# A change to a kernel

A Trainium2 kernel in Tile. Each change is traced through the code before it is run; then its result is given, and at the end why.

## The inputs

From the reference program:

~~~python
D_MODEL = 1024
BATCH = 1
SEQ = 512
DEPTH = 1
D_MIX = 2 * D_MODEL
D_ML = D_MIX // 2
N_ML_HEADS = 4
ML_HEAD_DIM = D_ML // N_ML_HEADS
QK_CONV = 4
ML_CHUNK = 128
D_CV = D_MIX - D_ML
CV_KERNEL = 31
N_IN = 2 * D_ML + D_ML + D_ML + 2 * N_ML_HEADS + 2 * D_CV
D_FF = ((8 * D_MODEL // 3 + 127) // 128) * 128
FFN_KERNEL = 3
N_MOD = 6
EPS = 1e-6
kernel_name = "hymba_style_mlstm_conformer_convffn_block"
_drawn_inputs = setup_inputs
def setup_inputs(seed: int = 0) -> dict:
    key = jax.random.key(seed)
    ks = jax.random.split(key, 24)
    def nrm(k, shape, scale):
        return jax.random.normal(k, shape, jnp.float32) * scale
    def gain(k, shape):
        return 1.0 + nrm(k, shape, 0.05)
    Ly = DEPTH
    fbias = jnp.linspace(3.0, 6.0, N_ML_HEADS, dtype=jnp.float32)[None, :] + nrm(ks[9], (Ly, N_ML_HEADS), 0.1)
    return {
        "x": nrm(ks[0], (BATCH, SEQ, D_MODEL), 1.0),
        "c": nrm(ks[1], (BATCH, D_MODEL), 1.0),
        "ada_w": nrm(ks[2], (Ly, D_MODEL, N_MOD * D_MODEL), 0.5 * D_MODEL ** -0.5),
        "ada_b": nrm(ks[3], (Ly, N_MOD * D_MODEL), 0.02),
        "mix_pre_g": gain(ks[4], (Ly, D_MODEL)),
        "mix_post_g": gain(ks[5], (Ly, D_MODEL)),
        "w_in": nrm(ks[6], (Ly, D_MODEL, N_IN), D_MODEL ** -0.5),
        "qk_conv_w": nrm(ks[7], (Ly, QK_CONV, 2 * D_ML), QK_CONV ** -0.5),
        "qk_conv_b": nrm(ks[8], (Ly, 2 * D_ML), 0.02),
        "igate_b": nrm(ks[10], (Ly, N_ML_HEADS), 0.1),
        "fgate_b": fbias,
        "ml_norm_g": gain(ks[11], (Ly, D_ML)),
        "cv_dw_w": nrm(ks[12], (Ly, CV_KERNEL, D_CV), CV_KERNEL ** -0.5),
        "cv_dw_b": nrm(ks[13], (Ly, D_CV), 0.02),
        "cv_ln_g": gain(ks[14], (Ly, D_CV)),
        "cv_ln_b": nrm(ks[15], (Ly, D_CV), 0.02),
        "w_out": nrm(ks[16], (Ly, D_MIX, D_MODEL), D_MIX ** -0.5),
        "ffn_pre_g": gain(ks[17], (Ly, D_MODEL)),
        "ffn_post_g": gain(ks[18], (Ly, D_MODEL)),
        "ffn_up": nrm(ks[19], (Ly, D_MODEL, 2 * D_FF), D_MODEL ** -0.5),
        "ffn_conv_w": nrm(ks[20], (Ly, FFN_KERNEL, 2 * D_FF), FFN_KERNEL ** -0.5),
        "ffn_conv_b": nrm(ks[21], (Ly, 2 * D_FF), 0.02),
        "ffn_down": nrm(ks[22], (Ly, D_FF, D_MODEL), D_FF ** -0.5),
    }
def setup_inputs(seed=0):
    import zlib
    import numpy as np
    out = dict(_drawn_inputs(seed))
    spreads = {}
    factors = {'mix_pre_g': 3.764,
     'mix_post_g': 3.507,
     'qk_conv_b': 64.0,
     'igate_b': 200.0,
     'ml_norm_g': 5.96,
     'cv_dw_b': 6.54,
     'cv_ln_g': 4.35,
     'cv_ln_b': 22.314,
     'ffn_pre_g': 3.004,
     'ffn_post_g': 3.99,
     'ffn_conv_b': 7.391}
    for name, (base, spread) in spreads.items():
        noise = np.random.default_rng([zlib.crc32(name.encode()), seed]).standard_normal(out[name].shape)
        drawn = base * np.exp(spread * noise) if base else spread * noise
        out[name] = __import__('jax').numpy.asarray(drawn.astype(out[name].dtype))
    for name, factor in factors.items():
        out[name] = (out[name] * factor).astype(out[name].dtype)
    return out
~~~

## The kernel

This version passes the check below. Parts that the changes do not touch are left out, as marked.

~~~python
from contextlib import ExitStack, contextmanager
import numpy as np
import concourse.bass as bass
import concourse.tile as tile
from concourse import mybir
from concourse._compat import with_exitstack
from concourse.masks import make_identity
F32 = mybir.dt.float32
F32R = mybir.dt.float32r
BF16 = mybir.dt.bfloat16
AF = mybir.ActivationFunctionType
ALU = mybir.AluOpType
PSUM = bass.MemoryType.PSUM
P = 128
D = 1024
T = 512
KT = D // P
NT = T // P
# ... lines 19 to 23 left out
LATER = 100000
EPS = 1e-6
SLOTS = 36
# ... lines 27 to 45 left out
PAIRS = 3
@with_exitstack
def decoder_layer(ctx, tc, w_glu0, x, c, adaT, vecs, w_glu, w_qko, w_v0, w_vo, w_mq, w_out, w_up, w_down, out):
    nc = tc.nc
    V, S, G, PE = nc.vector, nc.scalar, nc.gpsimd, nc.tensor
    const = ctx.enter_context(tc.tile_pool(name="const", bufs=1))
    slots = ctx.enter_context(tc.tile_pool(name="slots", bufs=SLOTS))
# ... lines 53 to 55 left out
    upool = ctx.enter_context(tc.tile_pool(name="upool", bufs=1))
    dram = ctx.enter_context(tc.tile_pool(name="dram", bufs=1, space=bass.MemoryType.DRAM))
    adas = ctx.enter_context(tc.tile_pool(name="adas", bufs=ADAS))
    small = ctx.enter_context(tc.tile_pool(name="small", bufs=6))
    psum = ctx.enter_context(tc.tile_pool(name="psum", bufs=1, space=PSUM))
    early_pool = tc.tile_pool(name="early", bufs=2)
    early_raws = early_pool.__enter__()
    @contextmanager
    def in_order():
# ... lines 65 to 69 left out
        for ins in traced[a:]:
            if ins.engine in (V.engine, S.engine, G.engine):
                if ins.engine in last:
                    tc.add_manual_dep(ins, last[ins.engine].name, mybir.DependencyInfo(mybir.DependencyClass.NoSync, mybir.DependencyReason.DATA),
                                      reason="program order")
                last[ins.engine] = ins
    def slot(name, dt=F32):
        return slots.tile([P, T], dt, tag="t", name=name)
# ... lines 78 to 82 left out
    def mmbank(name):
        return psum.tile([P, T], F32, tag="mm", bufs=4, name=name)
    def atbank(name):
        return psum.tile([P, T], F32, tag="at", bufs=2, name=name)
# ... lines 87 to 91 left out
    ident = const.tile([P, P], F32, name="ident")
    make_identity(nc, ident)
    ones = const.tile([P, P], F32, name="ones")
    V.memset(ones, 1.0)
    tri = const.tile([P, P], F32, name="tri")
    G.affine_select(out=tri, in_=ones, pattern=[[1, P]], compare_op=ALU.is_ge, fill=0.0, base=0, channel_multiplier=-1)
    cmask = const.tile([P, P], F32, name="cmask")
    V.memset(cmask, 0.0)
    G.affine_select(out=cmask, in_=cmask, pattern=[[1, P]], compare_op=ALU.is_ge, fill=1e30, base=0, channel_multiplier=-1)
    zero = const.tile([P, 1], F32, name="zero")
    V.memset(zero, 0.0)
    mhalf = const.tile([P, NT], F32, name="mhalf")
    V.memset(mhalf, -0.5)
    vec = const.tile([P, NVEC], F32, name="vec")
    cb = const.tile([P, D], F32, name="cb")
    crow = slots.tile([P, T], F32, tag="t", name="crow"), slots.tile([P, T], F32, tag="t", name="crow")
    for hf in range(2):
        nc.sync.dma_start(crow[hf][:1, :], c[hf * T : (hf + 1) * T].rearrange("(a n) -> a n", a=1))
    xn = [[slot(f"xn{tt}_{hf}") for hf in range(2)] for tt in range(NT)]
    def x_load(tts):
        for tt in tts:
# ... lines 113 to 119 left out
    def vcols(name, i, n):
        a = VEC[name][0] + i
        return vec[:, a : a + n]
    first_silu = const.tile([P, 1], F32, name="first_silu")
    S.activation(first_silu, zero, AF.Silu)
    for hf in range(2):
        S.activation(crow[hf][:1, :], crow[hf][:1, :], AF.Silu)
        PE.matmul(cps[:, hf * T : (hf + 1) * T], ones[:1, :], crow[hf][:1, :], start=True, stop=True)
    x_load(range(2, NT))
    mod = const.tile([P, 48], F32, name="mod")
# ... lines 130 to 135 stand in the diff
        else:
            r = adas.tile([P, D], F32, tag="ada", name=f"ada_{i}")
        load = nc.scalar.dma_start(r, adaT[i // 2][:, (i % 2) * D : (i % 2 + 1) * D])
        if load_behind is not None:
            tc.add_manual_dep(load.ins, load_behind.ins.name, mybir.DependencyInfo(mybir.DependencyClass.NoSync, mybir.DependencyReason.DATA),
                              reason="order on ScalarE")
        junk = small.tile([P, D], BF16, tag="junk", bufs=1, name=f"junk_{i}")
        t = V.scalar_tensor_tensor(out=junk, in0=r, scalar=1.0, in1=cb, op0=ALU.mult, op1=ALU.mult, accum_out=mod[:, i : i + 1])
        tc.add_manual_dep(t.ins, behind.ins.name, mybir.DependencyInfo(mybir.DependencyClass.NoSync, mybir.DependencyReason.DATA),
# ... lines 145 to 157 stand in the diff
        r = raws.tile([P, 2048], F32, tag="raw", name=name)
        nc.sync.dma_start(r[:, :n], view)
        return [w_split(r[:, a : min(a + T, n)], f"{name}_{a}", pool, tag, eng) for a in range(0, n, T)]
    def blk(pieces, b):
        hi, lo = pieces[b // 4]
        a = (b % 4) * P
        return hi[:, a : a + P], lo[:, a : a + P]
    def mm3(ps, a, b, start, stop, again=False):
        for i, (l, r) in enumerate(((a[0], b[0]), (a[0], b[1]), (a[1], b[0]))):
            PE.matmul(ps, l, r, start=start and i == 0, stop=stop and i == 2, skip_group_check=again)
    def colsum(acc, n, name, bank=atbank):
        ps = bank(name)
# ... lines 170 to 172 left out
    def bcast(col, n, name, bank=atbank):
        ps = bank(name)
# ... lines 175 to 177 left out
    def rms_part(ps, n, scale, name):
        m = n // P
        t = small.tile([P, NT], F32, tag="rt", name=f"{name}_t")
        V.tensor_scalar(out=t[:, :m], in0=ps[:, :m], scalar1=scale, scalar2=EPS, op0=ALU.mult, op1=ALU.add)
        r = small.tile([P, NT], F32, tag="rr", name=f"{name}_r")
        G.tensor_tensor(out=r[:, :m], in0=t[:, :m], in1=mhalf[:, :m], op=ALU.pow)
# ... lines 184 to 186 left out
    def first_load(k):
# ... lines 188 to 190 left out
        first.append(r)
# ... lines 192 to 195 left out
    xT_ps = [mmbank(f"xT{j}") if j < 4 else atbank(f"xT{j}") for j in range(KT)]
    def x_scale(tt, xs):
        for hf in range(2):
            if hf or tt == NT - 1:
                S.activation(xn[tt][hf], xn[tt][hf], AF.Identity, scale=xs[:, 1:])
            else:
                V.tensor_scalar(out=xn[tt][hf], in0=xn[tt][hf], scalar1=xs[:, 1:], scalar2=None, op0=ALU.mult)
# ... lines 203 to 205 left out
        for _ in range(n):
# ... lines 207 to 210 left out
    xjunks = [slot(f"xjunk{hf}") for hf in range(2)]
    keep_busy(WARM[0])
    for tt in range(NT):
        xsq = small.tile([P, 2], F32, tag="adap", name=f"xsq{tt}")
        V.scalar_tensor_tensor(out=xjunks[1], in0=xn[tt][1], scalar=1.0, in1=xn[tt][1], op0=ALU.mult, op1=ALU.mult, accum_out=xsq[:, 1:])
        S.activation(xjunks[0], xn[tt][0], AF.Square, accum_out=xsq[:, :1])
        xs = small.tile([P, 2], F32, tag="gsk", name=f"xs{tt}")
        if tt == NT - 1:
            V.tensor_scalar(out=xs[:, :1], in0=xsq[:, :1], scalar1=xsq[:, 1:], scalar2=D * EPS, op0=ALU.add, op1=ALU.add)
# ... lines 220 to 222 left out
        if tt < NT - 1:
            V.tensor_scalar(out=xs[:, :1], in0=xsq[:, :1], scalar1=xsq[:, 1:], scalar2=D * EPS, op0=ALU.add, op1=ALU.add)
        G.tensor_tensor(out=xs[:, 1:], in0=xs[:, :1], in1=mhalf[:, :1], op=ALU.pow)
        xss.append(xs)
    x_scale(NT - 1, xss[-1])
    bp1 = const.tile([P, KT], F32, name="bp1")
    G.tensor_scalar(out=bp1, in0=vcols("ada_b", 0, 2 * KT).rearrange("p (j two) -> p j two", two=2)[:, :, 0], scalar1=1.0, scalar2=None,
                    op0=ALU.add)
    g32 = const.tile([P, KT], F32, name="g32")
    G.tensor_scalar(out=g32, in0=vcols("mix_pre_g", 0, KT), scalar1=RD, scalar2=None, op0=ALU.mult)
    xr = [slot(f"xr{j}") for j in range(KT)]
    def x_out(j, eng):
# ... lines 235 to 238 left out
    def u_tiles(name):
        hi = upool.tile([P, KT, T], F32R, tag="uh", name=f"{name}h")
        lo = upool.tile([P, KT, T], F32R, tag="ul", name=f"{name}l")
        return hi, lo, [(hi[:, j, :], lo[:, j, :]) for j in range(KT)]
    _, _, u = u_tiles("u")
    def make_u(j, src, n, gs, sh, rb, hi, lo, name):
        t = slots.tile([P, T], F32, tag="t", name=f"{name}t")[:, :n]
        V.scalar_tensor_tensor(out=t, in0=src, scalar=gs, in1=rb, op0=ALU.mult, op1=ALU.mult)
        S.activation(hi, t, AF.Identity, bias=sh)
        V.scalar_tensor_tensor(out=lo, in0=t, scalar=sh, in1=hi.bitcast(F32), op0=ALU.add, op1=ALU.subtract)
    glu_ps = {}
    G0 = 6
# ... lines 251 to 254 left out
    def part_sum(k, i):
        if i == 0:
            parts[k] = small.tile([P, 2], F32, tag="adap", name=f"adap{k}"), small.tile([P, 2], F32, tag="gsk", name=f"gsk{k}")
        part = parts[k][0]
        junk = small.tile([P, D], BF16, tag="junk", bufs=1, name=f"junk{k}_{i}")
        V.scalar_tensor_tensor(out=junk, in0=first[k][:, i * D : (i + 1) * D], scalar=1.0, in1=cps, op0=ALU.mult, op1=ALU.mult,
                               accum_out=part[:, i : i + 1])
    def part_gains(k):
        part, gsk = parts[k]
        V.tensor_scalar(out=gsk[:, :1], in0=part[:, :1], scalar1=bp1[:, k : k + 1], scalar2=g32[:, k : k + 1], op0=ALU.add, op1=ALU.mult)
        V.tensor_scalar(out=gsk[:, 1:], in0=part[:, 1:], scalar1=vcol("ada_b", 2 * k + 1), scalar2=None, op0=ALU.add)
    parts = {}
    rows0 = {}
    def w_rows(k):
        rows0[k] = adas.tile([P, D], F32, tag="ada", name=f"wglu0_{k}")
        nc.sync.dma_start(rows0[k][:, : G0 * P], w_glu0[k])
    def w_part(k, a, n):
        wk.append(w_split(rows0[k][:, a : a + n], f"wglu0_{k}_{a}"))
    def glu_pass(ps, i, p):
        a, b = ((0, 0), (1, 0), (0, 1))[p]
        PE.matmul(ps, blk(wk, i)[a], u[k][b], start=k == 0 and p == 0, stop=k == KT - 1 and p == 1)
    for k in range(KT):
# ... lines 277 to 286 left out
        hi, lo = u[k]
        if k == 0:
# ... lines 289 to 292 left out
            sc, sh = parts[k][1][:, :1], parts[k][1][:, 1:]
            S.activation(hi, xT_ps[0], AF.Identity, scale=sc, bias=sh)
# ... lines 295 to 297 left out
            V.tensor_scalar(out=xr[0], in0=xT_ps[0], scalar1=sc, scalar2=sh, op0=ALU.mult, op1=ALU.add)
            G.tensor_tensor(out=lo, in0=xr[k], in1=hi.bitcast(F32), op=ALU.subtract)
            w_part(k, T, (G0 - 4) * P)
# ... lines 301 to 314 left out
            for p in range(3):
                for i in range(4, G0):
                    glu_pass(banks0[i], i, p)
        else:
# ... lines 319 to 322 left out
            w_part(k, T, (G0 - 4) * P)
# ... lines 324 to 326 left out
            sc, sh = parts[k][1][:, :1], parts[k][1][:, 1:]
            S.activation(hi, xr[k], AF.Identity, scale=sc, bias=sh)
            S.activation(xr[k], xr[k], AF.Identity, scale=sc, bias=sh)
            (V if k == KT - 1 else G).tensor_tensor(out=lo, in0=xr[k], in1=hi.bitcast(F32), op=ALU.subtract)
            if k < KT - 1:
                for p in range(3):
                    for i, ps in enumerate(banks0):
                        glu_pass(ps, i, p)
            else:
                for i, ps in enumerate(banks0):
                    glu_pass(ps, i, 0)
                for i, ps in enumerate(banks0):
                    glu_pass(ps, i, 2)
                    glu_pass(ps, i, 1)
# ... lines 341 to 346 stand in the diff
        glu_ps[i // 2, i % 2] = ps
    cspool.__exit__(None, None, None)
    early_pool.__exit__(None, None, None)
    vpool = ctx.enter_context(tc.tile_pool(name="vpool", bufs=2))
    cvs = ctx.enter_context(tc.tile_pool(name="cvs", bufs=CVS))
    cvpool.append(ctx.enter_context(tc.tile_pool(name="cvpool", bufs=2, space=PSUM)))
    cvx = [None] * KT
    gts = []
    mixq = {q: dram.tile([P, PAIRS * T], F32, tag=f"mixq{q}", name=f"mixq{q}") for q in range(1, 5)}
# ... lines 356 to 361 stand in the diff
        t = gts[i]
        S.activation(t, glu_ps[i, 1], AF.Tanh, scale=0.5)
        V.scalar_tensor_tensor(out=t, in0=t, scalar=1.0, in1=glu_ps[i, 0], op0=ALU.add, op1=ALU.mult)
        cvx[i] = t
    def proj(ps, pieces, off):
        for k in range(KT):
            mm3(ps, blk(pieces, off + k), u[k], k == 0, k == KT - 1)
    for i in range(G0 // 2):
# ... lines 370 to 377 stand in the diff
            glu_ps[i, half] = ps
        glu_gate(i)
    vs = [None] * H
    gz = const.tile([P, NT, 2 * H], F32, name="gz")
    GB = 2 * H
    def v_tile(h):
# ... lines 384 to 386 left out
    def make_v0():
# ... lines 388 to 394 left out
        banks = [mmbank(f"v0_{tt}") for tt in range(NT)]
        for tt, ps in enumerate(banks):
            ts = slice(tt * P, (tt + 1) * P)
            for k in range(KT):
                mm3(ps[:, :n], (u[k][0][:, ts], u[k][1][:, ts]), wv[k], k == 0, k == KT - 1)
            V.tensor_tensor(out=gz[:, tt, :], in0=ps[:, DH : DH + GB], in1=vcols("gate_b", 0, GB), op=ALU.add)
            S.activation(vs[0][tt][:, :DH], ps[:, :DH], AF.Copy)
    def part_of(two, tt):
        return two[tt // 2][:, (tt % 2) * DH : (tt % 2 + 1) * DH]
    def make_vo(h):
        w = [z for q in range(2) for z in w_load(w_vo[h - 1, q], f"wvo{h}_{q}")]
        v_tile(h)
        gate = [slot(f"so{h}_{i}") for i in range(2)]
        heads[h][3].extend(gate)
        def some(tt, ps, ks):
            ts = slice(tt * P, (tt + 1) * P)
            for k in ks:
                mm3(ps, (u[k][0][:, ts], u[k][1][:, ts]), w[k], k == 0, k == KT - 1, True)
        def values_out(tt, ps):
            S.activation(vs[h][tt][:, :DH], ps[:, :DH], AF.Copy)
            S.activation(part_of(gate, tt), ps[:, DH:], AF.Tanh, scale=0.5)
        for tt in range(NT if h < H - 1 else 2):
            ps = mmbank(f"vo{h}_{tt}")
# ... lines 418 to 420 left out
        if h == H - 1:
            both = [mmbank(f"vo{h}_{tt}") for tt in (2, 3)]
# ... lines 423 to 430 left out
    def conv4(ps, i, name):
        t = slot(f"{name}c")
        w = lambda tap: vcol("qk_conv_w", tap * 16 + i)
        S.activation(t, ps, AF.Identity, bias=vcol("qk_conv_b", i), scale=w(3))
        for d in range(1, 4):
            last_e[0] = V.scalar_tensor_tensor(out=t[:, d:], in0=ps[:, : T - d], scalar=w(3 - d), in1=t[:, d:], op0=ALU.mult, op1=ALU.add)
        S.activation(t, t, AF.Silu)
        return t
    hy = [None] * (2 * KT)
    heads = {}
    def head_load(h):
        pieces = []
        for part in range(2 if h else 3):
            pieces += w_load(w_qko[(2 * h + 1 if h else 0) + part], f"wqko{h}_{part}")
        heads[h] = (pieces, [], [], [])
    def head_proj(h, i):
        pieces, qs, ks, so = heads[h]
        ps = mmbank(f"qko{h}_{i}")
        proj(ps, pieces, i * KT)
        e = 2 * h + i % 2
        if i < 2:
            qs.append(conv4(ps, e, f"q{h}_{i}"))
        elif i < 4:
            ks.append(conv4(ps, 8 + e, f"k{h}_{i}"))
        else:
            t = slot(f"so{h}_{i}")
            S.activation(t, ps, AF.Tanh, scale=0.5)
            so.append(t)
    last_lo = [None]
    last_e = [None]
# ... lines 461 to 492 stand in the diff
        hi, lo = home
        S.activation(hi, src, AF.Copy)
        minus(lo, src, hi.bitcast(F32))
        for n, q in enumerate(which):
            left[p][f"s{q}"] = hi, lo, n * HT
    @contextmanager
    def urgent():
        tc.cur_priority -= LATER
        yield
        tc.cur_priority += LATER
    def attention(h):
        _, qs, ks, so = heads[h]
        for cc in range(NT):
            n = NS[cc]
            sp = atbank(f"s{h}_{cc}")
            for d in range(2):
                PE.matmul(sp[:, :n], ks[d][:, cc * P : (cc + 1) * P], qs[d][:, cc * P :], start=d == 0, stop=d == 1)
            last_e[0] = V.scalar_tensor_tensor(out=E[h][cc], in0=sp[:, :n], scalar=DH**-0.5, in1=E[h][cc], op0=ALU.mult, op1=ALU.mult)
# ... lines 511 to 514 left out
        hn = [slot(f"hn{h}_{i}") for i in range(2)]
        for tt in range(NT):
            o = atbank(f"o{h}_{tt}")
# ... lines 518 to 523 left out
            S.activation(hv, o[:, :DH], AF.Copy)
            S.activation(junk, hv, AF.Square, accum_out=ssq[:, tt : tt + 1])
            if h and tt % 2:
                V.scalar_tensor_tensor(out=hn[tt // 2], in0=so[tt // 2], scalar=1.0, in1=hn[tt // 2], op0=ALU.add, op1=ALU.mult)
# ... lines 528 to 531 left out
        V.tensor_tensor(out=dm, in0=dm, in1=em[:, :, h], op=ALU.max)
        V.reciprocal(rd, dm)
        V.scalar_tensor_tensor(out=ssq, in0=ssq, scalar=1.0 / DH, in1=rd, op0=ALU.mult, op1=ALU.mult)
        V.tensor_tensor(out=ssq, in0=ssq, in1=rd, op=ALU.mult)
        G.tensor_scalar(out=ssq, in0=ssq, scalar1=EPS, scalar2=None, op0=ALU.add)
        last_fac[0] = G.tensor_tensor(out=fac, in0=ssq, in1=mhalf, op=ALU.pow)
        if h == H - 1:
            V.tensor_tensor(out=fac, in0=fac, in1=rd, op=ALU.mult)
        for tt in range(NT):
            hv = hn[tt // 2][:, (tt % 2) * DH : (tt % 2 + 1) * DH]
            if h == H - 1:
                S.activation(hv, hv, AF.Copy, scale=fac[:, tt : tt + 1])
# ... lines 544 to 568 stand in the diff
    fa, fe, fu, fl, fr, lf = (g16(f"g_{i}") for i in ("fa", "fe", "fu", "fl", "fr", "lf"))
    S.activation(fa, fpre, AF.Abs)
    S.activation(fe, fa, AF.Exp, scale=-1.0)
    V.tensor_scalar(out=fu, in0=fe, scalar1=1.0, scalar2=None, op0=ALU.add)
    S.activation(fl, fu, AF.Ln)
    V.reciprocal(fr, fu)
    V.scalar_tensor_tensor(out=fa, in0=fu, scalar=-1.0, in1=fe, op0=ALU.add, op1=ALU.subtract)
    V.tensor_tensor(out=fr, in0=fr, in1=fa, op=ALU.mult)
    V.tensor_tensor(out=fl, in0=fl, in1=fr, op=ALU.subtract)
    V.scalar_tensor_tensor(out=lf, in0=fpre, scalar=0.0, in1=fl, op0=ALU.min, op1=ALU.subtract)
# ... lines 579 to 581 left out
    def head_tiles(name, dt, three=None):
        three = three or [slots.tile([P, T], dt, tag="t", name=f"{name}{i}") for i in range(3)]
# ... lines 584 to 586 left out
    Mhl = const.tile([P, T], F32R, name="Mhl")
    G.memset(Mhl.bitcast(F32), 0.0)
    pick = const.tile([P, H], F32R, name="pick")
    G.memset(pick.bitcast(F32), 0.0)
    for a in (0, LO):
        G.tensor_copy(pick[a : a + H, :], ident[a : a + H, a : a + H])
    def make_E(h):
        mb = atbank(f"Mb{h}")
        PE.matmul(mb, pick[:, h : h + 1].to_broadcast([P, P]), Mhl, start=True, stop=True)
        md = slot(f"Md{h}")
        V.tensor_tensor(out=md.rearrange("p (t m) -> p t m", t=NT), in0=mb.rearrange("p (t m) -> p t m", t=NT),
                        in1=cmask[:, None, :].to_broadcast([P, NT, P]), op=ALU.add)
        E[h] = head_tiles(f"E{h}", F32)
        for cc in range(NT):
            b = ga[:, cc, h : h + 1]
            S.activation(E[h][cc][:, :P], md[:, cc * P : (cc + 1) * P], AF.Exp, bias=b, scale=-1.0)
            if cc < NT - 1:
                S.activation(E[h][cc][:, P:], mb[:, (cc + 1) * P :], AF.Exp, bias=b, scale=-1.0)
# ... lines 605 to 607 left out
    fps = atbank("fcum")
# ... lines 609 to 613 left out
    V.tensor_tensor(out=ga, in0=gz[:, :, :H], in1=Fc, op=ALU.subtract)
    head_proj(0, 2)
    head_proj(0, 3)
    aps = atbank("aT")
    for tt in range(NT):
        PE.transpose(aps[:H, tt * P : (tt + 1) * P], ga[:, tt, :], ident)
    Mr = slot("Mr")[:H, :]
    V.tensor_tensor_scan(out=Mr, data0=aps[:H, :], data1=zero[:H, :].to_broadcast([H, T]), initial=0.0, op0=ALU.max, op1=ALU.max)
    S.activation(Mhl[:H, :], Mr, AF.Copy)
    V.tensor_tensor(out=Mhl[LO : LO + H, :], in0=Mr, in1=Mhl[:H, :].bitcast(F32), op=ALU.subtract)
    head_proj(0, 4)
    mps = atbank("mtok")
    mv = mps[:, : NT * H].rearrange("p (t h) -> p t h", t=NT)
    for tt in range(NT):
        PE.transpose(mv[:, tt, :], Mr[:, tt * P : (tt + 1) * P], ident[:H, :H])
    em = g16("em")
    V.tensor_tensor(out=em, in0=Fc, in1=mv, op=ALU.add)
    S.activation(em, em, AF.Exp, scale=-1.0)
    head_proj(0, 5)
    make_E(0)
    RD = float(D) ** 0.5
# ... lines 635 to 641 stand in the diff
        V.tensor_copy(t[:n, :], ps[:n, :P])
        for i in range(n // KT):
            queue.dma_start(rows_d[a // KT + i].rearrange("(j p) -> j p", p=P), t[i * KT : (i + 1) * KT, :])
    def row(i, make, name, queue=nc.scalar):
        rows = make(name) if make is not cvtile else [make(f"{name}r{hf}") for hf in range(2)]
        for hf, r in enumerate(rows):
            queue.dma_start(r, rows_d[i][hf * T : (hf + 1) * T].partition_broadcast(P))
        return rows
    def gain(i, first, g):
        V.scalar_tensor_tensor(out=gains[:, i * KT : (i + 1) * KT], in0=mod[:, first : first + KT], scalar=RD, in1=vcols(g, 0, KT),
                               op0=ALU.mult, op1=ALU.mult)
    x1_d = [[dram.tile([P, T], F32, tag=f"x1d{tt}_{hf}", name=f"x1d{tt}_{hf}") for hf in range(2)] for tt in range(NT)]
    def cvtile(name):
        return cvs.tile([P, T], F32, tag="cvs", name=name)
    def sq_sum(src, col, name):
        junk = small.tile([P, T], BF16, tag="junks", bufs=1, name=f"{name}junk")
        S.activation(junk, src, AF.Square, accum_out=col)
    last_factor = [None]
    def token_factor(sq, name):
        t = small.tile([P, 1], F32, tag="tt", name=f"{name}t")
        last_factor[0] = V.tensor_scalar(out=t, in0=sq[:, :1], scalar1=sq[:, 1:2], scalar2=D * EPS, op0=ALU.add, op1=ALU.add)
        r = small.tile([P, 1], F32, tag="tr", name=f"{name}r")
        G.tensor_tensor(out=r, in0=t, in1=mhalf[:, :1], op=ALU.pow)
        return r
    def tok(tt):
        return slice(tt * P, (tt + 1) * P)
    sc2 = mod[:, 24:40].rearrange("p (j two) -> p j two", two=2)
    msq = const.tile([P, 2 * NT], F32, name="msq")
    mixa = [mmbank(f"mixa{tt}") for tt in range(NT)]
    def mix_plain(n, banks, w, tts, start=False):
        k = PLAIN[n]
        for tt in tts:
            mm3(banks[tt], (hy[k][0][:, tok(tt)], hy[k][1][:, tok(tt)]), w, start, n == NP - 1, True)
# ... lines 675 to 691 left out
    def right_split(loaded, pool=None, tag="w"):
        r, name = loaded
        return [w_split(r[:, p * T : (p + 1) * T], f"{name}_{p}", pool, tag, G if p < 2 else V) for p in range(PAIRS)]
    def mix_product(which, w, banks, p, start=False):
        hi, lo, off = left[p][which]
        for q, ps in enumerate(banks):
            ts = slice(off + q * P, off + (q + 1) * P)
            mm3(ps, (hi[:, ts], lo[:, ts]), w[p], start and p == 0, p == PAIRS - 1, True)
    last_kept = [None]
    def kept(banks, name):
        out = [cvtile(f"{name}{q}") for q in range(2)]
        last_kept[0] = S.activation(out[0], banks[0], AF.Copy)
# ... lines 704 to 706 left out
    ysum = const.tile([P, T], F32, name="ysum")
    ysq = const.tile([P, T], F32, name="ysq")
    def behind(ins, anchor):
        tc.add_manual_dep(ins.ins, anchor.ins.name, mybir.DependencyInfo(mybir.DependencyClass.NoSync, mybir.DependencyReason.DATA),
                          reason="order on an engine")
    def conv_tile(j, every=CK):
        cp = cvbank(f"cv{j}")
        w = lambda tap: cvw[:, tap * KT + j : tap * KT + j + 1]
        S.activation(cp, cvx[j], AF.Identity, bias=vcol("cv_dw_b", j), scale=w(CK - 1))
        side = None
        for d in range(1, SIDE + 1):
            t = cvs.tile([P, T], F32, tag="cvs", name=f"cs{j}_{d}")
            if d == 1:
                V.memset(t[:, :d], 0.0)
            S.activation(t[:, d:], cvx[j][:, : T - d], AF.Copy, scale=w(CK - 1 - d))
            if side is not None:
                G.tensor_tensor(out=side[:, d:], in0=side[:, d:], in1=t[:, d:], op=ALU.add)
            else:
                side = t
        for n, d in enumerate(range(SIDE + 1, CK)):
            tap = V.scalar_tensor_tensor(out=cp[:, d:], in0=cvx[j][:, : T - d], scalar=w(CK - 1 - d), in1=cp[:, d:], op0=ALU.mult, op1=ALU.add)
            if every < CK and n % every == 0:
                behind(tap, last_e[0])
# ... lines 730 to 732 left out
        S.activation(y, cp, AF.Copy)
        if side is not None:
            G.tensor_tensor(out=y, in0=y, in1=side, op=ALU.add)
        ys[j] = y
        if j:
            mean_of = ys[0] if j == 1 else ysum
            dl = cvtile(f"ydl{j}")
            V.scalar_tensor_tensor(out=dl, in0=mean_of, scalar=-1.0 / j, in1=y, op0=ALU.mult, op1=ALU.add)
            dst = ysq if j == 1 else dl
            S.activation(dst, dl, AF.Square, scale=(j / (j + 1.0)) ** 0.5)
            if j > 1:
                G.tensor_tensor(out=ysq, in0=ysq, in1=dl, op=ALU.add)
            G.tensor_tensor(out=ysum, in0=mean_of, in1=y, op=ALU.add)
    FREE = 5
    tc.cur_priority += LATER
    for j in range(FREE):
        for _ in conv_tile(j):
            pass
    tc.cur_priority -= LATER
# ... lines 752 to 756 left out
    def pace():
        tc.cur_priority += LATER
        next(paced, None)
        tc.cur_priority -= LATER
    def norm_mean():
        tot = cvbank("ytot")
        PE.matmul(tot, ones, ysum, start=True, stop=True)
        dm = cvtile("ydm")
        V.scalar_tensor_tensor(out=dm, in0=tot, scalar=-1.0 / P, in1=ysum, op0=ALU.mult, op1=ALU.add)
        S.activation(dm, dm, AF.Square, scale=KT**-0.5)
        V.tensor_tensor(out=ysq, in0=ysq, in1=dm, op=ALU.add)
        for j in range(KT):
            last_mean[0] = V.scalar_tensor_tensor(out=ys[j], in0=tot, scalar=-1.0 / D, in1=ys[j], op0=ALU.mult, op1=ALU.add)
# ... lines 770 to 772 left out
    def norm_sums():
        yr.append(colsum(ysq, T, "ry_s", cvbank))
    def norm_factor():
        yr.append(rms_part(yr[0], T, 1.0 / D, "ry"))
    def norm_rows():
        yr.append(bcast(yr[1], T, "ry_b", cvbank))
    def norm_scale(a, b):
        for j in range(a, b):
            V.tensor_tensor(out=ys[j], in0=ys[j], in1=yr[2], op=ALU.mult)
    def norm_silu(a, b):
        for j in range(a, b):
            S.activation(ys[j], ys[j], AF.Silu, bias=vcol("cv_ln_b", j), scale=vcol("cv_ln_g", j))
    def norm_split(a, b):
        for j in range(a, b):
            hi, lo = slot(f"yh{j}", F32R), slot(f"yl{j}", F32R)
            S.activation(hi, ys[j], AF.Copy)
            last_yl[0] = V.tensor_tensor(out=lo, in0=ys[j], in1=hi.bitcast(F32), op=ALU.subtract)
            hy[KT + j] = (hi, lo)
# ... lines 791 to 801 stand in the diff
            head_proj(1, 1)
            pace()
            next(steps)
            pace()
            head_proj(1, 2)
            pace()
# ... lines 808 to 837 left out
        next(values)
        if h < H - 2:
            turns = steps
        else:
            for _ in steps:
                pass
# ... lines 844 to 850 stand in the diff
    for i in range(20, 24):
        ada_block(i, last_mean[0])
    ada_done(16, 24)
    gain(0, 16, "mix_post_g")
    tc.cur_priority -= LATER
    wo = {}
# ... lines 857 to 860 left out
    w11 = right_split(right_load(w_mq[0], "m11"))
    w21 = right_split(right_load(w_mq[2], "m21"))
    wt2 = right_split(right_load(mixq[2], "mt2"))
    with in_order():
# ... lines 865 to 867 left out
        wt3 = right_load(mixq[3], "mt3")
# ... lines 869 to 875 left out
        wt4 = right_load(mixq[4], "mt4")
# ... lines 877 to 886 left out
        for t, ps in zip(k1, low):
            V.tensor_tensor(out=ps, in0=ps, in1=t, op=ALU.add)
# ... lines 889 to 908 left out
    spare.append(upool.tile([P, KT, T], F32, tag="ul", name="spare"))
    for _ in steps:
# ... lines 911 to 914 left out
    for n in range(6, NP - 2):
        mix_first(n)
        if n == 6:
            send_rows(0, KT)
    banks = [atbank(f"mixb{tt}") if tt < 2 else cvbank(f"mixb{tt}") for tt in range(NT)]
    mg = [slot(f"mg{tt}") for tt in range(NT)]
    x1 = side_parts("x1_0") + side_parts("x1_1")
    x1 = [x1[2 * tt : 2 * tt + 2] for tt in range(NT)]
    wide1 = vpool.tile([P, 2 * T + 8], F32, tag="vh", name="g1r")
    g1r = row(0, lambda n: [wide1[:, :T], wide1[:, T : 2 * T]], "g1")
    EARLY = 2
    wt1 = right_load(mixq[1], "mt1")
# ... lines 927 to 933 left out
    with in_order():
# ... lines 935 to 939 left out
        for t, ps in zip(ku3, banks):
            V.tensor_tensor(out=t, in0=ps, in1=t, op=ALU.subtract)
        for t, ps in zip(ku2, banks):
            V.tensor_tensor(out=ps, in0=ps, in1=t, op=ALU.subtract)
        we = wo1_split(wo1_load(0, EARLY), 0, EARLY)
        w22 = right_split(right_load(w_mq[3], "m22"), slots, "t")
# ... lines 946 to 950 left out
        for tt, ps in enumerate(mixa):
            V.tensor_tensor(out=mg[tt], in0=ps, in1=g1r[0], op=ALU.mult)
            sq_sum(ps, msq[:, 2 * tt : 2 * tt + 1], f"mixa{tt}")
        for p in range(PAIRS):
            mix_product("s4", w22, banks[:2], p)
        for t, ps in zip(ku3, banks[2:]):
            V.tensor_tensor(out=ps, in0=ps, in1=t, op=ALU.add)
        for n in range(EARLY):
# ... lines 959 to 965 stand in the diff
            for hf in range(2):
                nc.sync.dma_start(x1[tt][hf], x[tok(tt), hf * T : (hf + 1) * T])
    u2h = upool.tile([P, 2, KT, HT], F32R, tag="uh", name="u2h")
    u2l = upool.tile([P, 2, KT, HT], F32R, tag="ul", name="u2l")
    uns = {}
    def chain_sums(tt):
        ps = banks[tt]
        sq_sum(ps, msq[:, 2 * tt + 1 : 2 * tt + 2], f"mixb{tt}")
        un = adas.tile([P, D], F32, tag="ada", name=f"un{tt}")
        uns[tt] = [un[:, :T], un[:, T:]]
        r = token_factor(msq[:, 2 * tt : 2 * tt + 2], f"rm{tt}")
        V.tensor_tensor(out=uns[tt][1], in0=ps, in1=g1r[1], op=ALU.mult)
        return r
    def chain_x(tt, r):
        xsq = small.tile([P, 2], F32, tag="xsq", name=f"xsq{tt}")
# ... lines 981 to 1005 stand in the diff
    def raw_up(i):
        r = raws.tile([P, 2048], F32, tag="raw", name=f"wup{i}")
        nc.sync.dma_start(r, w_up[i])
        up_w[i] = []
        return r
    def up_split(i, r, pool, tag):
        q = len(up_w[i])
        up_w[i].append(w_split(r[:, q * T : (q + 1) * T], f"wup{i}_{q * T}", pool, tag, V))
    NE = 2
    early = []
    def halves(z):
        return z.rearrange("p (h t) -> p h t", h=2)
    def x1_store(tt):
        for hf in range(2):
            nc.sync.dma_start(x1_d[tt][hf], x1[tt][hf])
    def up_half(th, i, only=None, ks=range(KT)):
        for half, ps in enumerate(early[i]):
            if only not in (None, half):
                continue
            for k in ks:
                mm3(ps[:, th * HT : (th + 1) * HT], blk(up_w[i], half * KT + k), (u2h[:, th, k, :], u2l[:, th, k, :]), k == 0, k == KT - 1)
# ... lines 1027 to 1035 stand in the diff
        for tt in range(2):
            mix_last(tt, 0, LAST)
        for _ in range(2):
            up_split(1, raw1, slots, "t")
        r = chain_sums(0)
        r = chain_x(0, r)
        up_split(1, raw1, slots, "t")
        x1_store(0)
        raw2 = raw_up(2)
        chain_u(0, r)
        mix_last(2, 0, 4)
        turn_tile(0, mmbank)
        mix_last(2, 4, LAST)
# ... lines 1049 to 1078 stand in the diff
    up_half(1, 0)
    up_half(1, 1, 0)
    for k in range(KT):
        mm3(halves(early[1][1]), blk(up_w[1], KT + k), (u2h[:, :, k, :], u2l[:, :, k, :]), k == 0, k == KT - 1)
    for _ in range(4):
        up_split(3, raw3, wpool, "w")
    def conv3(ps, i, name):
        t = cvtile(f"{name}c")
        w = lambda tap: vcol("ffn_conv_w", tap * 44 + i)
        S.activation(t, ps, AF.Identity, bias=vcol("ffn_conv_b", i), scale=w(2))
        for d in range(1, 3):
            V.scalar_tensor_tensor(out=t[:, d:], in0=ps[:, : T - d], scalar=w(2 - d), in1=t[:, d:], op0=ALU.mult, op1=ALU.add)
# ... lines 1091 to 1097 left out
    def weight_load(j):
        sums[j] = side(f"b{j}")
        behind(nc.scalar.dma_start(sums[j], w_down[j]), anchor[0])
    def weight_sums(j):
        b11, b12, b21, b22 = (sums[j][:, a : a + T] for a in range(0, 4 * T, T))
        V.tensor_tensor(out=b11, in0=b12, in1=b11, op=ALU.subtract)
        G.tensor_tensor(out=b12, in0=b22, in1=b12, op=ALU.subtract)
        V.tensor_tensor(out=b22, in0=b22, in1=b11, op=ALU.subtract)
        G.tensor_tensor(out=b21, in0=b21, in1=b22, op=ALU.subtract)
    def weight_store(j):
        behind(nc.scalar.dma_start(spill_t[:, j * 4 * T : (j + 1) * 4 * T], sums.pop(j)), anchor[0])
    af, asum = [], []
    anchor = [None]
    def split_f(src, name, wide, home=None):
        if home is not None:
            hi, lo = home
        elif wide:
            hl = vpool.tile([P, 2 * T + 8], F32R, tag="vh", name=name)
            hi, lo = hl[:, :T], hl[:, T : 2 * T]
        else:
            hi, lo = slot(f"{name}h", F32R), slot(f"{name}l", F32R)
        S.activation(hi, src, AF.Copy)
        V.tensor_tensor(out=lo, in0=src, in1=hi.bitcast(F32), op=ALU.subtract)
        return hi, lo
    for i in range(NF):
        if i < NE:
            pa, pg = early[i]
        else:
# ... lines 1126 to 1128 left out
            if i in (4, 8, 12, 16):
                ada_block(38 + i // 2, last_lo[0])
                ada_block(39 + i // 2, last_lo[0])
# ... lines 1132 to 1134 left out
            if i == 20:
                send_rows(3 * KT, KT)
            both = []
            for half in range(2):
                ps = mmbank(f"up{i}_{half}")
                for k in range(KT):
                    mm3(halves(ps), blk(pieces, half * KT + k), (u2h[:, :, k, :], u2l[:, :, k, :]), k == 0, k == KT - 1)
                both.append(ps)
# ... lines 1143 to 1146 left out
        if i % 2 == 0:
            x_, r_, *more = side_parts(f"f{i}") if i >= AT[-1] else [slot(f"f{q}{i}") for q in "xr"]
        cs = slice(i % 2 * HT, (i % 2 + 1) * HT)
        V.tensor_tensor(out=x_[:, cs], in0=a[:, :HT], in1=g[:, :HT], op=ALU.mult)
        V.tensor_tensor(out=r_[:, cs], in0=a[:, HT:], in1=g[:, HT:], op=ALU.mult)
        if i % 2:
            y_, q_ = more or [slot(f"f{q}{i}") for q in "yq"]
            G.tensor_tensor(out=y_[:, :HT], in0=r_[:, :HT], in1=r_[:, HT:], op=ALU.add)
# ... lines 1155 to 1172 left out
    for tt, hf, make in [(2, 1, atbank), (3, 1, atbank), (0, 0, cvbank), (1, 0, cvbank), (0, 1, mmbank), (1, 1, mmbank), (2, 0, mmbank), (3, 0, mmbank)]:
# ... lines 1174 to 1177 left out
    def product(weights, left, th, hf, name, js=range(JP), start=False, by_tile=JP):
# ... lines 1179 to 1195 left out
    def piece(left, q, w, ps, start, stop):
        hi, lo, off = left
# ... lines 1198 to 1203 left out
    def keep(th, hf, name, make=cvtile):
# ... lines 1205 to 1212 left out
    def back(q, a, b, size):
# ... lines 1214 to 1216 left out
        for n in range(0, (b - a) * size, T):
            m = min(T, (b - a) * size - n)
            hi, lo = slot(f"{q}_{a}_{n}h", F32R), slot(f"{q}_{a}_{n}l", F32R)
# ... lines 1220 to 1244 left out
        for hf in range(2):
# ... lines 1246 to 1250 left out
        return V.tensor_tensor(out=res[tt, hf], in0=banks[tt][hf], in1=g2r[hf], op=ALU.mult)
    def finish(tt, r):
        for hf in (1, 0):
# ... lines 1254 to 1259 left out
    for tt in range(0, NT, 2):
        xr[tt, 0], xr[tt, 1], xr[tt + 1, 0], xr[tt + 1, 1] = side_parts(f"xr{tt}")
    for tt in range(2):
        x1_load(tt)
    late = product(t4, a22_left, 1, 0, "p4", range(1, JP), by_tile=JP - 4)
    for tt in range(2, NT):
        x1_load(tt)
    for tt in range(2):
        for hf in range(2):
# ... lines 1269 to 1271 left out
    for tt in range(2, NT):
        square(tt, 1)
        scaled(tt, 1)
    for tt in range(2, NT):
# ... lines 1276 to 1321 left out
def kernel(**inputs):
# ... lines 1323 to 1326 left out
    for name, a in _layout(inputs).items():
        arrays[f"in_{name}"] = a
        args.append(nc.dram_tensor(f"in_{name}", a.shape, mybir.dt.from_np(a.dtype), kind="ExternalInput").ap())
# ... lines 1330 to 1336 left out
~~~

## The check

Each version is built for the chip and then run in the instruction-level simulator with its race detector on. The run must end, and the outputs must be finite and agree with the reference within bounds. A version can fail by a data race, a semaphore race, a deadlock, NaN or inf, wrong values, a read of memory that it has not written, or a refusal by the build. The simulator fills memory that was never written with NaN and refuses most reads of bytes that still belong to an earlier tile. Tile gives a tile its slot at its first write; tiles of one tag take their slots in the order in which the code first writes them, while other ready work may be reordered; a deadlock over slots is found when the kernel is built.

## Change 1, to the kernel above

~~~diff
--- before.py
+++ after.py
@@ -130,6 +130,7 @@
     spare = []
     cvw = const.tile([P, CK * KT], F32, name="cvw")
     ghalf = const.tile([P, KT], F32, name="ghalf")
+    nhalf = const.tile([P, KT], F32, name="nhalf")
     def ada_block(i, behind, load_behind=None):
         if i % 6 < 4 and 24 <= i < 40:
             r = spare[0][:, 2 * (i % 6) : 2 * (i % 6) + 2, :].rearrange("p j t -> p (j t)")
@@ -145,13 +146,14 @@
                           reason="order on VectorE")
     def ada_done(a, b):
         V.tensor_tensor(out=mod[:, a:b], in0=mod[:, a:b], in1=vcols("ada_b", a, b - a), op=ALU.add)
+    last_w = [None]
     def w_split(src, name, pool=None, tag="w", eng=None):
         n = src.shape[1]
         pool = pool or wpool
         hi = pool.tile([P, T], F32R, tag=tag, name=f"{name}h")
         lo = pool.tile([P, T], F32R, tag=tag, name=f"{name}l")
         S.activation(hi[:, :n], src, AF.Copy)
-        (eng or G).tensor_tensor(out=lo[:, :n], in0=src, in1=hi[:, :n].bitcast(F32), op=ALU.subtract)
+        last_w[0] = (eng or G).tensor_tensor(out=lo[:, :n], in0=src, in1=hi[:, :n].bitcast(F32), op=ALU.subtract)
         return hi, lo
     def w_load(view, name, pool=None, tag="w", eng=None):
         n = view.shape[1]
@@ -341,6 +343,7 @@
         if k == 6:
             V.tensor_scalar(out=cvw, in0=vcols("cv_dw_w", 0, CK * KT), scalar1=0.5, scalar2=None, op0=ALU.mult)
             V.tensor_scalar(out=ghalf, in0=vcols("ml_norm_g", 0, KT), scalar1=0.5, scalar2=None, op0=ALU.mult)
+            V.tensor_scalar(out=nhalf, in0=vcols("ml_norm_g", 0, KT), scalar1=-0.5, scalar2=None, op0=ALU.mult)
     S.activation(cb, cps, AF.Copy)
     opening.__exit__(None, None, None)
     for i, ps in enumerate(banks0):
@@ -356,6 +359,11 @@
     def mix_copy(n):
         q, a = ((1, 0), (3, 1), (2, 3), (4, 2))[n]
         nc.sync.dma_start(mixq[q], w_mq[a])
+    def mix_add(q, src):
+        tc.cur_priority += LATER
+        tc.add_manual_dep(G.dma_start(mixq[q], src, accum_op=ALU.add, max_dma_last_dim=2048).ins, last_w[0].ins.name,
+                          mybir.DependencyInfo(mybir.DependencyClass.NoSync, mybir.DependencyReason.DATA), reason="order on an engine")
+        tc.cur_priority -= LATER
     def glu_gate(i):
         if i % 4 == 0:
             gts.extend(side_parts(f"gt{i}"))
@@ -370,8 +378,11 @@
         glu_gate(i)
     for i in range(G0 // 2, KT):
         glu_weights(i)
-        if i < G0 // 2 + 4:
-            mix_copy(i - G0 // 2)
+        if i < G0 // 2 + 2:
+            mix_copy(2 * (i - G0 // 2))
+            mix_copy(2 * (i - G0 // 2) + 1)
+        else:
+            mix_add(*((1, w_mq[1]), (3, w_mq[3]), (2, mixq[1]))[i - G0 // 2 - 2])
         for half in range(2):
             ps = mmbank(f"glu{i}_{half}")
             proj(ps, glu_w[i], half * KT)
@@ -461,32 +472,30 @@
     last_fac = [None]
     HT = T // 2
     left = [{} for _ in range(PAIRS)]
-    halfy = {}
     def minus(out, a, b, eng=G):
         return eng.tensor_tensor(out=out, in0=a, in1=b, op=ALU.subtract)
-    def left_parts(h, e, y):
+    def left_parts(h, t0, t1):
         z = left[h]
-        if e == 0:
-            halfy[h] = y
-            a11 = slot(f"ma{h}", F32R)
-            S.activation(a11[:, :HT], y[:, :HT], AF.Copy)
-            minus(a11[:, HT:], y[:, :HT], a11[:, :HT].bitcast(F32))
-            z["11"] = a11[:, :HT], a11[:, HT:], 0
-            return
-        x = halfy.pop(h)
+        c0, c1 = 2 * h, 2 * h + 1
+        g0, g1, n0 = ghalf[:, c0 : c0 + 1], ghalf[:, c1 : c1 + 1], nhalf[:, c0 : c0 + 1]
+        yx = slot(f"myx{h}")
+        S.activation(yx[:, HT:], t0[:, HT:], AF.Copy, scale=g0)
+        a11 = slot(f"ma{h}", F32R)
+        S.activation(a11[:, :HT], t0[:, :HT], AF.Copy, scale=g0)
+        S.activation(yx[:, :HT], t1[:, HT:], AF.Copy, scale=g1)
         hi, lo = slot(f"mh{h}", F32R), slot(f"ml{h}", F32R)
-        S.activation(hi, y, AF.Copy)
-        minus(lo, y, hi.bitcast(F32))
+        S.activation(hi, t1, AF.Copy, scale=g1)
+        z["14"], z["23"] = a, b = slot(f"ms14_{h}"), slot(f"ms23_{h}")
+        V.scalar_tensor_tensor(out=a11[:, HT:], in0=t0[:, :HT], scalar=g0, in1=a11[:, :HT].bitcast(F32), op0=ALU.mult, op1=ALU.subtract)
+        V.scalar_tensor_tensor(out=a[:, :HT], in0=t0[:, HT:], scalar=g0, in1=yx[:, :HT], op0=ALU.mult, op1=ALU.subtract)
+        V.scalar_tensor_tensor(out=b[:, :HT], in0=t0[:, :HT], scalar=n0, in1=a[:, :HT], op0=ALU.mult, op1=ALU.add)
+        V.scalar_tensor_tensor(out=b[:, HT:], in0=t0[:, :HT], scalar=g0, in1=yx[:, HT:], op0=ALU.mult, op1=ALU.subtract)
+        V.scalar_tensor_tensor(out=a[:, HT:], in0=t1[:, :HT], scalar=g1, in1=b[:, :HT], op0=ALU.mult, op1=ALU.add)
+        last_lo[0] = V.scalar_tensor_tensor(out=lo, in0=t1, scalar=g1, in1=hi.bitcast(F32), op0=ALU.mult, op1=ALU.subtract)
+        z["11"] = a11[:, :HT], a11[:, HT:], 0
         z["12"], z["22"] = (hi, lo, 0), (hi, lo, HT)
-        z["14"], z["23"] = a, b = slot(f"ms14_{h}"), slot(f"ms23_{h}")
-        minus(a[:, :HT], x[:, HT:], y[:, HT:])
-        minus(b[:, :HT], a[:, :HT], x[:, :HT])
-        minus(b[:, HT:], x[:, :HT], x[:, HT:])
-        G.tensor_tensor(out=a[:, HT:], in0=y[:, :HT], in1=b[:, :HT], op=ALU.add)
+        tc.cur_priority += LATER
         sums_split(h, "23", (slot(f"ms23h{h}", F32R), slot(f"ms23l{h}", F32R)))
-    def mix_add(q, src):
-        tc.cur_priority += LATER
-        behind(G.dma_start(mixq[q], src, accum_op=ALU.add, max_dma_last_dim=2048), last_fac[0])
         tc.cur_priority -= LATER
     def sums_split(p, which, home):
         src = left[p].pop(which)
@@ -544,25 +553,26 @@
                 continue
             V.tensor_scalar(out=hv, in0=hv, scalar1=fac[:, tt : tt + 1], scalar2=rd[:, tt : tt + 1], op0=ALU.mult, op1=ALU.mult)
         yield
+        turned_h = []
         for e in range(2):
             tp = atbank(f"hT{h}_{e}")
             for tt in range(NT):
                 src = hn[tt // 2][:, (tt % 2) * DH + e * P : (tt % 2) * DH + (e + 1) * P]
                 PE.transpose(tp[:, tt * P : (tt + 1) * P], src, ident)
-            t = tp if h else so[e]
             if not h:
-                V.scalar_tensor_tensor(out=t, in0=t, scalar=1.0, in1=tp, op0=ALU.add, op1=ALU.mult)
-            g = ghalf[:, 2 * h + e : 2 * h + e + 1]
+                V.scalar_tensor_tensor(out=tp, in0=so[e], scalar=1.0, in1=tp, op0=ALU.add, op1=ALU.mult)
+            turned_h.append(tp)
             if h < PAIRS:
-                y = slot(f"hy{h}_{e}") if h else t
-                S.activation(y, t, AF.Copy, scale=g)
-                left_parts(h, e, y)
+                if e:
+                    left_parts(h, *turned_h)
                 continue
+            t, g = tp, ghalf[:, 2 * h + e : 2 * h + e + 1]
             hi, lo = slot(f"hh{h}_{e}", F32R), slot(f"hl{h}_{e}", F32R)
             S.activation(hi, t, AF.Copy, scale=g)
             last_lo[0] = V.scalar_tensor_tensor(out=lo, in0=t, scalar=g, in1=hi.bitcast(F32), op0=ALU.mult, op1=ALU.subtract)
             hy[2 * h + e] = (hi, lo)
     make_v0()
+    mix_add(4, mixq[2])
     def g16(name):
         return const.tile([P, NT, H], F32, name=name)
     fpre = gz[:, :, H : 2 * H]
@@ -635,7 +645,7 @@
     gains = const.tile([P, 4 * KT], F32, name="gains")
     rows_d = [dram.tile([D], F32, tag=f"row{i}", name=f"row_d{i}") for i in range(4)]
     def send_rows(a, n, queue=nc.scalar):
-        ps = mmbank(f"gT{a}") if a == KT else atbank(f"gT{a}")
+        ps = atbank(f"gT{a}")
         PE.transpose(ps[:n, :P], gains[:, a : a + n], ident)
         t = side(f"gTs{a}") if a == 3 * KT else slot(f"gTs{a}") if a == 0 else vpool.tile([P, 2 * T + 8], F32, tag="vh", name=f"gTs{a}")
         t = t[:, :P]
@@ -791,11 +801,6 @@
     for h in range(H - 1):
         head_load(h + 1)
         steps = attention(h)
-        if h == 1:
-            mix_add(1, w_mq[1])
-            mix_add(3, w_mq[3])
-        if h == 2:
-            mix_add(2, mixq[1])
         if h == 0:
             head_proj(1, 0)
             next(steps)
@@ -844,7 +849,6 @@
         next(values)
         if h == H - 2:
             norm_sums()
-    mix_add(4, mixq[2])
     tc.cur_priority += LATER
     for i in range(16, 20):
         ada_block(i, scaled)
@@ -959,7 +963,6 @@
             mix_plain(n, banks, we[n], (0, 1))
         wo += wo1_split(wo1_load(EARLY + 4, NP), EARLY + 4, NP)
     V.scalar_tensor_tensor(out=gains[:, KT : 2 * KT], in0=sc2[:, :, 0], scalar=1.0, in1=vcols("ffn_pre_g", 0, KT), op0=ALU.add, op1=ALU.mult)
-    V.tensor_copy(gains[:, 2 * KT : 3 * KT], sc2[:, :, 1])
     V.tensor_scalar(out=gains[:, KT : 2 * KT], in0=gains[:, KT : 2 * KT], scalar1=RD, scalar2=None, op0=ALU.mult)
     def x1_in(tts):
         for tt in tts:
@@ -981,25 +984,37 @@
         for hf, m in enumerate((mg[tt], uns[tt][1])):
             V.scalar_tensor_tensor(out=x1[tt][hf], in0=m, scalar=r, in1=x1[tt][hf], op0=ALU.mult, op1=ALU.add)
             sq_sum(x1[tt][hf], xsq[:, hf : hf + 1], f"x1_{tt}_{hf}")
-        for hf, un in enumerate(uns[tt]):
-            V.tensor_tensor(out=un, in0=x1[tt][hf], in1=gs2r[hf], op=ALU.mult)
         return token_factor(xsq, f"rf{tt}")
     def chain_u(tt, r):
         for hf, un in enumerate(uns[tt]):
-            V.scalar_tensor_tensor(out=un, in0=un, scalar=r, in1=sh2r[hf], op0=ALU.mult, op1=ALU.add)
+            V.tensor_scalar(out=un, in0=x1[tt][hf], scalar1=r, scalar2=None, op0=ALU.mult)
     turned = {}
     def turn_tile(tt, bank=atbank):
         turned[tt] = [bank(f"xT{tt}_{hf}") for hf in range(2)]
         for tp, un in zip(turned[tt], uns[tt]):
             for i in range(NT):
                 PE.transpose(tp[:, i * P : (i + 1) * P], un[:, i * P : (i + 1) * P], ident)
-    def turn_out(tt):
-        for hf, tp in enumerate(turned[tt]):
-            js = slice(NT * hf, NT * (hf + 1))
-            part = tp.rearrange("p (j t) -> p j t", j=NT)
-            hi, lo = (z[:, tt // 2, js, (tt % 2) * P : (tt % 2 + 1) * P] for z in (u2h, u2l))
-            S.activation(hi, part, AF.Copy)
-            last_lo[0] = V.tensor_tensor(out=lo, in0=part, in1=hi.bitcast(F32), op=ALU.subtract)
+    zs = {}
+    def turn_z(tt, hf):
+        z = zs[tt, hf] = cvtile(f"z{tt}_{hf}")
+        tp = turned[tt][hf]
+        for i in range(NT):
+            j = NT * hf + i
+            cs, gs, sh = slice(i * P, (i + 1) * P), gains[:, KT + j : KT + j + 1], sc2[:, j, 1:]
+            if hf:
+                V.tensor_scalar(out=z[:, cs], in0=tp[:, cs], scalar1=gs, scalar2=sh, op0=ALU.mult, op1=ALU.add)
+            else:
+                S.activation(z[:, cs], tp[:, cs], AF.Identity, scale=gs, bias=sh)
+    def turn_views(tt, hf):
+        js = slice(NT * hf, NT * (hf + 1))
+        hi, lo = (z[:, tt // 2, js, (tt % 2) * P : (tt % 2 + 1) * P] for z in (u2h, u2l))
+        return zs[tt, hf].rearrange("p (j t) -> p j t", j=NT), hi, lo
+    def turn_hi(tt, hf):
+        z, hi, _ = turn_views(tt, hf)
+        S.activation(hi, z, AF.Copy)
+    def turn_lo(tt, hf):
+        z, hi, lo = turn_views(tt, hf)
+        last_lo[0] = V.tensor_tensor(out=lo, in0=z, in1=hi.bitcast(F32), op=ALU.subtract)
     def mix_last(tt, a, b):
         for n in range(a, b):
             mix_plain(EARLY + n, banks, wo[n], (tt,))
@@ -1027,9 +1042,6 @@
     up_w = {0: w_load(w_up[0], "wup0", slots, "t", V)}
     x1_in(range(1))
     raw1 = raw_up(1)
-    send_rows(KT, 2 * KT, nc.sync)
-    gs2r = row(1, cvtile, "gs2", nc.sync)
-    sh2r = row(2, cvtile, "sh2", nc.sync)
     x1_in(range(1, NT))
     LAST = NP - EARLY
     with in_order():
@@ -1049,30 +1061,51 @@
         r = chain_sums(1)
         r = chain_x(1, r)
         x1_store(1)
-        turn_out(0)
         chain_u(1, r)
+        turn_z(0, 0)
+        turn_z(0, 1)
+        turn_hi(0, 0)
+        turn_lo(0, 0)
         mix_last(3, 0, 4)
         turn_tile(1)
         mix_last(3, 4, LAST)
+        early += [[mmbank(f"up{i}_{half}") for half in range(2)] for i in range(NE)]
         r = chain_sums(2)
+        turn_hi(0, 1)
+        turn_lo(0, 1)
         r = chain_x(2, r)
         x1_store(2)
         raw3 = raw_up(3)
-        turn_out(1)
         chain_u(2, r)
-        early += [[mmbank(f"up{i}_{half}") for half in range(2)] for i in range(NE)]
-        up_half(0, 0, 0)
+        turn_z(1, 0)
+        turn_z(1, 1)
+        turn_hi(1, 0)
+        turn_lo(1, 0)
+        up_half(0, 0, 0, range(4))
+        turn_hi(1, 1)
+        turn_lo(1, 1)
+        up_half(0, 0, 0, range(4, KT))
         turn_tile(2)
+        r = chain_sums(3)
         up_half(0, 0, 1)
+        r = chain_x(3, r)
         up_half(0, 1, 0, range(3))
-        r = chain_sums(3)
-        r = chain_x(3, r)
-        up_split(1, raw1, slots, "t")
         x1_store(3)
         chain_u(3, r)
-        turn_out(2)
+        turn_z(2, 0)
+        turn_z(2, 1)
         turn_tile(3, cvbank)
-        turn_out(3)
+        turn_hi(2, 0)
+        turn_lo(2, 0)
+        turn_hi(2, 1)
+        turn_lo(2, 1)
+        turn_z(3, 0)
+        turn_z(3, 1)
+        turn_hi(3, 0)
+        turn_lo(3, 0)
+        turn_hi(3, 1)
+        turn_lo(3, 1)
+        up_split(1, raw1, slots, "t")
         up_half(0, 1, 0, range(3, KT))
         for _ in range(4):
             up_split(2, raw2, wpool, "w")
~~~

### Trace

1. The hunks in diff order:
 - `nhalf`: new const tile [128, 8] F32.
 - `last_w`: records the low-half instruction of each `w_split`.
 - `nhalf` is written on VectorE at k == 6.
 - `mix_add` is defined earlier and anchored on `last_w`.
 - In the glu loop, copies are issued in pairs and three adds are moved here.
 - `left_parts` is rewritten over two PSUM tiles. `halfy` is gone, and `yx` is a new tile of tag "t".
 - Head end: both `hT` banks (tag "at", 2 buffers) are kept together. The last add follows `make_v0()`.
 - `send_rows` always uses `atbank`. The old add calls are removed.
 - `gains[:, 2*KT:3*KT]` is no longer written.
 - `chain_x`/`chain_u` lose the row gains. `turn_out` becomes `turn_z`, `turn_hi` and `turn_lo` with cvs tiles `z`.
 - Rows 1 and 2 are removed. The ordered block is rearranged.

2. `nhalf`. Its only write is `scalar1=-0.5` over `vcols("ml_norm_g", 0, KT)`, once in the k loop, before any head. It covers all 8 columns. `left_parts` reads column 2h, which is 0, 2 or 4. Growth is 32 bytes per partition.

3. `mix_add` names. Is `behind` or `last_w[0]` unset at the first call, i = 5? The new body calls `tc.add_manual_dep` directly, so the later `behind` is not needed. `w_part` has called `w_split` in the k loop, so `last_w[0]` is an instruction. Whether the `glu_weights` or v0 splits run on G or V is in left-out lines. A NoSync edge to an older instruction cannot close a cycle in itself.

4. Order of the DRAM sums. The loop runs i = 3..7.
 - i = 3: `mix_copy(0)`, `mix_copy(1)`, so mixq1 = w0 and mixq3 = w1.
 - i = 4: `mix_copy(2)`, `mix_copy(3)`, so mixq2 = w3 and mixq4 = w2.
 - i = 5: mixq1 += w1. i = 6: mixq3 += w3. i = 7: mixq2 += mixq1.
 - After `make_v0()`: mixq4 += mixq2.
 
 The tuple index i-5 takes 0, 1, 2, within its three entries. The old sequence was the same 1, 3, 2, 4. The Trainium skill's DMA page warns that an accumulating DMA beside another access of the same bytes loses writes unless the earlier semaphore is awaited. Here each `mixq` is a tile of the `dram` pool, so copy to add (WAW) and add to read (RAW) are recorded dependencies with generated waits. The add is issued from G, as accumulation requires. GpSimd may stall behind such a wait, but the DMAs awaited need nothing from later G work.

5. Algebra of `left_parts`. Let x = g0·t0 and y = g1·t1, with halves L and R.
 - Old: a = [xR−yR, yL+bL], b = [aL−xL, xL−xR].
 - New: yx = [yR, xR]. aL = g0·t0R − yxL = xR−yR. bL = n0·t0L + aL = aL−xL, since n0 = −g0. bR = g0·t0L − yxR = xL−xR. aR = g1·t1L + bL.
 
 All four match. `a11` is the high and low of xL, and `hi, lo` split y. The gain columns 2h and 2h+1 equal the old 2h+e. Each half is written before it is read.

6. Operands. Every new `scalar_tensor_tensor` takes one PSUM tensor (`t0` or `t1`) and one SBUF tensor. For h = 0, `out=tp, in0=so[e], in1=tp` also has only one PSUM input and writes 4-byte elements. The PSUM page's limit is one PSUM tensor input per VectorE instruction, and pointer scalars do not count. The in-place write is elementwise at the same positions. G is given only SBUF operands: `sums_split` reads ms23. S and V both read t0 and t1; cross-engine access to one bank is serialized by Tile's bank tracking.

7. Can keeping both `hT` banks deadlock? No `atbank` is requested between hT_0, hT_1 and the end of the unordered part of `left_parts`; e = 0 only appends. Releasing the banks now needs six "t" tiles: yx, ma, mh, ms14, ms23, ml.
 - Old count for h = 1 up to ms23: hy_0, ma, hy_1, mh, ml, ms14, ms23 = 7. The new count is 6.
 - For h = 0 the two `so` tiles served as y and were held through, also 7. Now they are free after the two gate products.
 - `hn` is last read by the transposes, before the new tiles are needed.
 - ms23h and ms23l follow: old 9, new 8.
 
 The new demand is never above the old one, so 36 slots that sufficed still do. First writes go yx, ma, mh, ms14, ms23, ml, and none of these waits for a later one.

8. Priority pairing. The added `tc.cur_priority += LATER` before `sums_split` pairs with the retained `-=` line after it, and `mix_add` has its own pair. The counter balances. Low priority delays ms23h but does not block it, because its source is already written.

9. `send_rows`. The printed remaining calls use a = 0 and a = 3*KT. The column block 2*KT..3*KT is left unwritten. The only readers shown were the removed `send_rows(KT, 2 * KT)` and rows 1 and 2, and the uses of `gs2r` and `sh2r` are removed as well. Nothing printed reads the gap.

10. Values of the normed input. Old: x1·gs·r + sh, broadcast by column. New: x1·r, transposed, then gs and sh per partition. Turned tile hf, block i holds channels (4·hf+i)·128+p. `gains[:, KT + j]` and `sc2[:, j, 1:]` with j = NT·hf+i hold the same channel. First: tt = 0, hf = 0, i = 0, j = 0. Middle: hf = 1, i = 0, j = 4. Last: hf = 1, i = 3, j = 7. RD is folded into the gains once, as before. Four blocks of 128 fill all 512 columns of `z`. `sc2` columns were already read at this point for the gains.

11. `uns` lifetime. `chain_sums` writes `uns[tt][1]`, `chain_x` reads it, then `chain_u` writes both halves from `x1[tt][hf]`. So `uns[tt][0]` has a writer before `turn_tile`. `x1` is still live, and the store to `x1_d` only reads it.

12. PSUM in the ordered block.
 - turned[0] takes two "mm" banks; up0_0 and up0_1 take the others. up1_0 and up1_1 reuse those freed by `turn_z(0, 0)` and `turn_z(0, 1)`, which precede them. Moving `early +=` takes no slot before a first write.
 - turned[1] takes "at" after banks[0] and banks[1] are read in `chain_sums(0)` and `(1)`.
 - turned[2] takes "at" after both `turn_z(1, …)`.
 - turned[3] takes cv banks after `chain_sums(3)`.
 
 Every release stands earlier in the code than the request, so the imposed V, S and G order adds no backward wait.

13. cvs tiles. z0_0 and z0_1 are done at `turn_lo(0, 1)`, before z1_0. z2 is done before z3. At most two are live, against the four row tiles (gs2 ×2, sh2 ×2) that fitted here. CVS is not printed, but demand falls.

14. Reads of `u2h`/`u2l`. `up_half(0, 0, 0, range(4))` reads k = 0..3 of tokens 0..255, which is hf 0 of tt 0 and 1. `turn_hi/lo(0, 0)` and `(1, 0)` precede it. `range(4, KT)` follows both (1, 1) calls. start fires at k = 0, stop at k = 7. No matmul stands between the two parts in the code, so no `first_mm` clears its bits. `up_half(1, …)` comes after `turn_lo(3, 1)`.

15. The moved `up_split(1, raw1, …)` is the fourth piece. Blocks for half 0, k = 0..7 use pieces 0 and 1, which exist. Piece 3 is needed only for half 1 at k ≥ 4, after the block. raw1 already overlapped raw2 and raw3 in the old order. If raw3 waits for raw1, nothing on V before that split needs raw3.

16. `last_lo[0]` is now also set for heads 0 to 2. Hidden users could receive an older anchor, still an earlier VectorE instruction; those lines are left out.

17. Weighing. No step reached a fault. The riskiest new access is the pair of `hT` banks held while six "t" slots are obtained. The 6-against-7 count, with `turned_h.append(tp)` followed by `left_parts` with no bank request between, closes it. Second is the early accumulate chain, closed by tracked `dram` tiles. The forecast is that this version runs to the end with correct values; the remaining doubt is hidden anchors and pool sizes.

Verdict before the run: it passes the check (chance of passing: 85 in 100).

### Result

The version passed the check.

## Why change 1 passed

A near version read memory that it had not written, or went out of bounds:

~~~text
RuntimeError: Attempt to read data for sbuf tensor u2h_3848 (id: 677) accessed memory that's potentially conflicting with
  - ms14_3135 (line 863, id: 510)
~~~

From that version to this one:

~~~diff
--- before.py
+++ after.py
@@ -1082,8 +1082,9 @@
         turn_hi(1, 0)
         turn_lo(1, 0)
-        up_half(0, 0, 0)
-        turn_tile(2)
+        up_half(0, 0, 0, range(4))
         turn_hi(1, 1)
         turn_lo(1, 1)
+        up_half(0, 0, 0, range(4, KT))
+        turn_tile(2)
         r = chain_sums(3)
         up_half(0, 0, 1)
~~~

The tightest new access is the first `up_half(0, 0, 0, ...)`. For th = 0 it reads `u2h[:, 0, k, :]`, that is, tokens 0 to 255 of tiles 0 and 1. `turn_hi` and `turn_lo` now write one `hf` at a time, so `(1, 0)` fills only k 0 to 3 of tile 1, and k 4 to 7 wait for `turn_hi(1, 1)` and `turn_lo(1, 1)`. The passing version reads `range(4)` first, then both (1, 1) calls, then `range(4, KT)`.

The near version ran `up_half(0, 0, 0)` with all eight k before `turn_hi(1, 1)`, so u2h k 4 to 7, tokens 128 to 255, had no writer in front. Its message refuses a read of `u2h_3848`. The message does not name the reading instruction; the matmul at k = 4 is likely the one. Why the stale bytes carry the name `ms14_3135` is not settled by the printed lines. The kernel before the change was safe because `turn_out(1)` wrote both halves before `up_half(0, 0, 0)`.

The deciding rule comes from the check's text and the message: for most reads, the one in the message among them, bytes must be written under that tile before they are read. That a read gets a dependency only on writes that stand earlier in the code is an inference from the repair, which moves the two (1, 1) calls in front of the read.

The trace in hindsight. The forecast was right. Step 14 decided it: it matched `range(4)` to hf 0 and `range(4, KT)` to the (1, 1) calls. Step 17 nevertheless ranked the `hT` banks as riskiest and not this read.

Step 16 is false: "Hidden users could receive an older anchor". Before the change the printed code set `last_lo[0]` only for head 3 and in `turn_out`, so for heads 0 to 2 the new anchor is a more recent instruction.

Step 7's 6 against 7 and 8 against 9 recount correctly, but they count tiles per head and not how long `ms23` is held under `LATER`. The pass settles that the slots suffice. Steps 3, 13, 15 and 16 rested partly on left-out lines or pool sizes; the pass leaves no simulator fault there. Chip behaviour is not run.

To carry over. When one full-tile producer is split into half-tile producers, list for every reader moved between them which k blocks and token columns it touches, and check that each of those bytes has a writer earlier in the code.
